# A change to a kernel

A Trainium2 kernel in raw Bass for eight cores. Each change is traced through the code before it is run; then its result is given, and at the end why.

## The inputs

From the reference program:

~~~python
D_MODEL = 1024
BATCH = 8
SEQ = 2048
DEPTH = 1
RET_HEADS = 4
RET_DK = 64
RET_DV = 128
RET_CHUNK = 128
RET_ROPE_BASE = 10000.0
SWA_HEADS = 8
SWA_KV_HEADS = 2
SWA_HEAD_DIM = 64
SWA_GROUP = SWA_HEADS // SWA_KV_HEADS
WINDOW = 128
SWA_BLOCK = WINDOW
NUM_BUCKETS = 32
MAX_DISTANCE = 128
RET_QK = RET_HEADS * RET_DK
RET_V = RET_HEADS * RET_DV
SWA_Q = SWA_HEADS * SWA_HEAD_DIM
SWA_KV = SWA_KV_HEADS * SWA_HEAD_DIM
D_MIX = RET_V + SWA_Q
SPLIT_SIZES = (RET_QK, RET_QK, RET_V, RET_V, SWA_Q, SWA_KV, SWA_KV, SWA_Q)
D_IN = sum(SPLIT_SIZES)
NORM_EPS = 1e-6
GN_EPS = 1e-5
NEG_INF = -1e30
def setup_inputs(seed: int = 0) -> dict:
    key = jax.random.key(seed)
    ks = jax.random.split(key, 9)
    f32 = jnp.float32
    x = jax.random.normal(ks[0], (BATCH, SEQ, D_MODEL), f32)
    norm_w = 1.0 + 0.02 * jax.random.normal(ks[1], (D_MODEL,), f32)
    w_in = jax.random.normal(ks[2], (D_MODEL, D_IN), f32) * D_MODEL ** -0.5
    ret_norm_w = 1.0 + 0.02 * jax.random.normal(ks[3], (RET_V,), f32)
    q_norm_w = 1.0 + 0.02 * jax.random.normal(ks[4], (SWA_HEAD_DIM,), f32)
    k_norm_w = 1.0 + 0.02 * jax.random.normal(ks[5], (SWA_HEAD_DIM,), f32)
    sinks = 0.5 * jax.random.normal(ks[6], (SWA_HEADS,), f32)
    rel_bias = 0.1 * jax.random.normal(ks[7], (NUM_BUCKETS, SWA_HEADS), f32)
    w_out = jax.random.normal(ks[8], (D_MIX, D_MODEL), f32) * D_MIX ** -0.5
    return {"x": x, "norm_w": norm_w, "w_in": w_in, "ret_norm_w": ret_norm_w,
            "q_norm_w": q_norm_w, "k_norm_w": k_norm_w, "sinks": sinks,
            "rel_bias": rel_bias, "w_out": w_out}
~~~

## The kernel

This version passes the check below. Parts that the changes do not touch are left out, as marked.

~~~python
import math
from contextlib import ExitStack
import numpy as np
import concourse.bass as bass
import concourse.mybir as mybir
from concourse.bass_utils import run_bass_kernel_spmd
F32 = mybir.dt.float32
BF16 = mybir.dt.bfloat16
AF = mybir.ActivationFunctionType
ALU = mybir.AluOpType
AX = mybir.AxisListType
D_MODEL = 1024
SEQ = 2048
NT = SEQ // 128
D_IN = 2816
N_CORES = 8
NORM_EPS = 1e-6
GN_EPS = 1e-5
C_QK, C_V, C_RG, C_SQ, C_SKV, C_SG = 0, 512, 1024, 1536, 2048, 2304
LEAD = 4
# ... lines 21 to 42 stand in the diff
    nf = np.maximum(n, 1).astype(np.float32)
    large = max_exact + (np.log(nf / np.float32(max_exact)) / np.float32(math.log(128 / max_exact))
                         * np.float32(32 - max_exact)).astype(np.int32)
    large = np.minimum(large, 31)
    return np.where(n < max_exact, n, large)
def _consts():
    c = {}
    c["ident"] = np.eye(128, dtype=np.float32)
    jj = np.arange(128)[:, None]
    ii = np.arange(128)[None, :]
    c["maskc"] = (ii >= jj).astype(np.float32)
    bk = _t5_bucket_np((127 - np.arange(256)) % 128)
    oh = np.zeros((32, 256), np.float32)
    oh[bk, np.arange(256)] = 1.0
    c["oh"] = np.tile(oh, (3, 1))
    half = 32
    inv_freq = 10000.0 ** (-np.arange(half, dtype=np.float64) / half)
    pos = np.arange(SEQ, dtype=np.float64)
    ang = pos[:, None] * inv_freq[None, :]
    h = np.arange(4, dtype=np.float64)
    gamma = 1.0 - np.exp2(-5.0 - h)
    s = np.concatenate([gamma[None, :] ** (pos[:, None] - SEQ // 2),
                        gamma[None, :] ** (SEQ // 2 - pos[:, None]) * (64.0 ** -0.5)], axis=1)
    rope = np.stack([np.cos(ang)[:, None, :] * s[:, :, None], np.sin(ang)[:, None, :] * s[:, :, None]], axis=1)
    c["rope"] = rope.reshape(SEQ, 512).astype(np.float32)
# ... lines 68 to 70 left out
def build_nc():
    nc = bass.Bass("TRN2", target_bir_lowering=False)
    def din(name, shape):
        return nc.dram_tensor(name, list(shape), F32, kind="ExternalInput").ap()
    x_d = din("x", [SEQ, D_MODEL])
    win_d = din("w_in", [D_MODEL, D_IN])
    wout_d = din("w_out", [D_MODEL, D_MODEL])
# ... lines 78 to 83 stand in the diff
            return es.enter_context(nc.sbuf_tensor("s_" + name, list(shape), dt))
        def sem(name):
            return es.enter_context(nc.semaphore(name))
        def sems(text):
            return [sem(name) for name in text.split()]
        w_in_bf = sb("w_in_bf", [128, 8, D_IN], BF16)
        w_out_bf = sb("w_out_bf", [128, 8, D_MODEL], BF16)
        par = sb("par", [128, P_N])
# ... lines 92 to 95 left out
        eps6 = sb("eps6", [128, 1])
        eps5 = sb("eps5", [128, 1])
        oh_bf = sb("oh_bf", [96, 256], BF16)
        rb3 = sb("rb3", [96, 8], BF16)
# ... lines 100 to 106 stand in the diff
        ss = [sb(f"ss{i}", [128, 4]) for i in range(2)]
        xn = [sb(f"xn{i}", [128, D_MODEL], BF16) for i in range(2)]
        xT = [sb(f"xT{i}", [128, 8, 128], BF16) for i in range(NXT)]
        t1 = sb("t1", [128, 512])
        t2 = sb("t2", [128, 512])
        qkr = [sb(f"qkr{i}", [128, 512], BF16) for i in range(5)]
        qkT = [sb(f"qkT{i}", [128, 4, 128], BF16) for i in range(5)]
        vb = [sb(f"vb{i}", [128, 512], BF16) for i in range(5)]
        gates = sb("gates", [128, 1024])
# ... lines 116 to 124 left out
        ys = sb("ys", [128, 1024])
        mixed = sb("mixed", [128, D_MODEL], BF16)
        Pff = sb("Pff", [128, 1024])
# ... lines 128 to 130 left out
        gate_r, gate_s = gates[:, 0:512], gates[:, 512:1024]
        ybuf, gs2 = ys[:, 0:512], ys[:, 512:1024]
        Pf = [Pff[:, 0:512], Pff[:, 512:1024]]
        bank = [es.enter_context(nc.psum_tensor(f"p_b{i}", [128, 512], F32)) for i in range(8)]
# ... lines 135 to 141 stand in the diff
        P_QK = [bank[0], bank[1], bank[2], bank[7]]
        P_V = [bank[5], bank[6], bank[0], bank[1]]
        P_SQ = [bank[2], bank[5], bank[6], bank[7]]
        P_SKV = [bank[0], bank[1], bank[4], bank[3]]
# ... lines 146 to 153 left out
        def b_sq(f):
            return P_SQ[f] if f < LEAD else B_SQ
        def b_skv(f):
            return P_SKV[f] if f < LEAD else B_SKV
# ... lines 158 to 169 stand in the diff
        (a_sum, a_ln, a_rs, a_vb, a_sqq, a_sqk, a_vx, a_lnq, a_rq, a_qkT, a_gr, a_gs, a_qnT, a_p, a_lng, a_gn,
         a_e, a_es) = sems(
# ... lines 172 to 182 stand in the diff
            return tile[:, :].rearrange("p (h f d) -> p h f d", h=8, f=2)
        def wait_xT(engine, t):
            if t <= LEAD:
                engine.wait_ge(v_xT, 2 * t + 2)
            else:
                engine.wait_ge(d_xT[t % 2], 16 * ((t - LEAD - 1) // 2 + 1))
        def wait_qkT(engine, t):
            if t < LEAD:
                engine.wait_ge(a_qkT, t + 1)
            else:
                engine.wait_ge(d_qkT[t % 2], 16 * ((t - LEAD) // 2 + 1))
        def wait_qnT(engine, t):
            if t < LEAD:
# ... lines 196 to 218 stand in the diff
            def load_rot(t):
# ... lines 220 to 246 stand in the diff
            def turn_qn(f):
                sp.wait_ge(v_qn, f + 1)
                sp.wait_ge(v_kn, 2 * f + 2)
                if f > LEAD + 1:
                    sp.wait_ge(p_s, n_scores(f - LEAD))
                sp.dma_start_transpose(out=qknT[f % 6][:, :, :], in_=qkn[f % 2][:, :]).then_inc(d_qnT[f % 2], 16)
            def turn_ret(t):
                sp.wait_ge(g_mr, t + 1)
                if t > 1:
                    sp.wait_ge(p_o, 2 * t - 2)
                sp.dma_start_transpose(out=mT[t % 2][:, 0:4, :], in_=mixed[:, 0:512]).then_inc(d_mTr, 16)
            def turn_swa(t):
                sp.wait_ge(v_ms, 2 * t + 2)
                if t > 1:
                    sp.wait_ge(p_o, 2 * t - 2)
                sp.dma_start_transpose(out=mT[t % 2][:, 4:8, :], in_=mixed[:, 512:1024]).then_inc(d_mTs, 16)
# ... lines 263 to 290 stand in the diff
                    turn_swa(t - 1)
                if t + 7 < NT:
                    load_x(t + 7)
                if t + 6 < NT:
                    load_rot(t + 6)
                if t + 1 < NT:
                    load_xr(t + 1)
                if f < NT:
                    turn_qk(f)
                if f + 2 < NT:
                    turn_x(f + 2)
                if t > 0:
                    store(t - 1, 0)
                turn_ret(t)
                if f < NT:
                    turn_qn(f)
                if t > 0:
                    store(t - 1, 1)
            turn_swa(NT - 1)
            store(NT - 1, 0)
            store(NT - 1, 1)
            for i in range(2 * NXR):
# ... lines 313 to 319 stand in the diff
                    pe.wait_ge(v_kn, 2)
                    pe.wait_ge(a_vx, 1)
                for c in range(8):
                    ins = pe.transpose(T_X[t][:, c * 128:(c + 1) * 128], xn[t % 2][:, c * 128:(c + 1) * 128], ident[:, :])
                ins.then_inc(p_x, 1)
            def project(t, out, c0, n, done):
# ... lines 326 to 338 stand in the diff
            def proj_qk(f):
                if f > LEAD:
                    pe.wait_ge(v_qn, f)
                project(f, b_qk(f), C_QK, 512, p_qk)
            def proj_v(f):
                if f < 2:
                    pe.wait_ge(a_e, 2)
                if f == 2 or f == 3:
                    pe.wait_ge(v_rot, f - 1)
# ... lines 348 to 353 left out
                project(f, b_v(f), C_V, 512, p_v)
            def proj_sq(f):
                if f == 0:
                    pe.wait_ge(v_rot, 3)
                if f == 1 or f == 2:
                    pe.wait_ge(a_vb, f)
                if f == 3:
                    pe.wait_ge(v_rot, 4)
                if f >= LEAD:
                    pe.wait_ge(v_rot, f + 1)
                project(f, b_sq(f), C_SQ, 512, p_sq)
            def proj_skv(f):
# ... lines 366 to 373 left out
                project(f, b_skv(f), C_SKV, 256, p_skv)
            def proj_rg(t):
# ... lines 376 to 379 left out
                project(t, B_RG, C_RG, 512, p_rg)
            def proj_sg(t):
                if t == 0:
                    pe.wait_ge(v_kn, 2 * LEAD)
                    pe.wait_ge(a_vx, LEAD)
                if t > 0:
# ... lines 386 to 392 stand in the diff
                    pe.wait_ge(a_qkT, f - 1)
                for p in range(4):
                    ins = pe.transpose(T_QK[f][:, p * 128:(p + 1) * 128], qkr[f % 5][:, p * 128:(p + 1) * 128], ident[:, :])
                ins.then_inc(p_tqk, 1)
# ... lines 397 to 407 left out
            def scores_cur(t):
# ... lines 409 to 415 left out
                if t > 1:
                    pe.wait_ge(v_ot, 2 * t - 2)
                for g in range(2):
                    score(t, 0, g, B_SC[g])
            def scores_prev(t):
                pe.wait_ge(v_ms, 2 * t)
# ... lines 422 to 432 left out
            def ret_state(t):
# ... lines 434 to 438 left out
                for p in range(2):
                    ins = pe.matmul(B_KV[:, p * 256:(p + 1) * 256], qkr[t % 5][:, 256 + p * 128:256 + (p + 1) * 128],
# ... lines 441 to 455 left out
            def attend(t):
                pe.wait_ge(g_p, n_scores(t + 1))
                if t + 1 < NT:
                    pe.wait_ge(v_T, 2 * t + 2)
                for g in range(2):
                    if g == 1 and t == 0:
                        pe.wait_ge(a_qnT, LEAD)
                    if g == 1 and t > 0:
                        pe.wait_ge(v_ot, 2 * t - 1)
# ... lines 465 to 472 left out
            def out_proj(t, hf):
                if hf == 0 and t + 1 < NT:
                    pe.wait_ge(a_p, n_scores(t + 2))
                if hf == 0 and t + 1 == NT:
                    pe.wait_ge(v_ms, 2 * NT)
                if hf == 1 and t + 1 < NT:
                    pe.wait_ge(v_sT, 2 * t + 4)
# ... lines 480 to 491 stand in the diff
                        pe.wait_ge(d_mTs, 16 * (t + 1))
                    ins = pe.matmul(B_O[hf][:, :], mT[t % 2][:, c, :], w_out_bf[:, c, hf * 512:(hf + 1) * 512],
                                    start=c == 0, stop=c == 7)
                ins.then_inc(p_o, 1)
# ... lines 496 to 498 left out
                ins = pe.matmul(B_E[i // 64][:, (i % 64) * 8:(i % 64 + 1) * 8], oh_bf[:, 127 - i:255 - i], rb3[:, :],
                                start=True, stop=True)
                if i % 64 == 63:
                    ins.then_inc(p_e, 1)
# ... lines 503 to 513 stand in the diff
                transpose_qk(f)
            for f in range(LEAD):
                proj_sq(f)
            for f in range(LEAD):
# ... lines 518 to 550 left out
        def act_program(act):
            def norm_stat(t):
                act.wait_ge(dx[t % NXS], 16 * (t // NXS + 1))
                if 1 < t < LEAD + 3:
                    act.wait_ge(p_x, t - 1)
                if t >= LEAD + 3:
                    wait_xT(act, t - 2)
                act.activation(xn[t % 2][:, :], xs[t % NXS][:, :], AF.Square,
                               accum_out=ss[t % 2][:, 0:1]).then_inc(a_sum, 1)
                act.wait_ge(a_sum, t + 1)
                if t == 0:
                    act.wait_ge(v_set, 2)
                act.activation(ss[t % 2][:, 1:2], ss[t % 2][:, 0:1], AF.Ln, bias=eps6[:, 0:1],
                               scale=1.0 / D_MODEL).then_inc(a_ln, 1)
                act.wait_ge(a_ln, t + 1)
                act.activation(ss[t % 2][:, 2:3], ss[t % 2][:, 1:2], AF.Exp, scale=-0.5).then_inc(a_rs, 1)
            def bias_exp(half):
                act.wait_ge(p_e, half + 1)
                act.wait_ge(v_mt, 7)
                act.activation(EBp[:, :, half * 64:(half + 1) * 64].rearrange("p h i -> p i h"),
                               B_E[half][:, :].rearrange("p (i h) -> p i h", h=8), AF.Exp,
                               bias=mtmp[:, 5:6], scale=1.0).then_inc(a_e, 1)
# ... lines 573 to 587 left out
            def copy_sv(f):
                if f == 0:
                    act.wait_ge(g_set, 8)
# ... lines 591 to 594 left out
            def qk_norm(f):
                act.wait_ge(v_redq, f + 1)
                act.wait_ge(v_redk, f + 1)
                act.activation(ssq[f % 5][:, 10:20], ssq[f % 5][:, 0:10], AF.Ln, bias=eps6[:, 0:1],
                               scale=1.0 / 64).then_inc(a_lnq, 1)
# ... lines 600 to 602 left out
                act.activation(ssq[f % 5][:, 20:30], ssq[f % 5][:, 10:20], AF.Exp, scale=-0.5).then_inc(a_rq, 1)
# ... lines 604 to 611 left out
            def gate_ret(t):
                act.wait_ge(p_rg, t + 1)
                if t > 0:
                    act.wait_ge(g_mr, t)
                act.activation(gate_r, B_RG[:, :], AF.Silu).then_inc(a_gr, 1)
            def gate_swa(t):
                act.wait_ge(p_sg, t + 1)
                if t > 0:
                    act.wait_ge(g_gs, 2 * t)
                act.activation(gate_s, B_SG[:, :], AF.Silu).then_inc(a_gs, 1)
            def exps(t, which):
                for g in range(2):
                    n = n_scores(t) + 2 * which + g
                    act.wait_ge(p_s, n + 1)
                    if n > 1:
                        act.wait_ge(g_p, n - 1)
                    act.activation(Pf[n % 2], (B_SP if which else B_SC)[g][:, :], AF.Exp, bias=mtmp[:, 6:7],
                                   scale=1.0).then_inc(a_p, 1)
            def gn_norm(t):
                act.wait_ge(v_ag, t + 1)
                b = bmv[t % 2]
                act.activation(b[:, 8:12], b[:, 0:8].rearrange("p (h s) -> p h s", s=2)[:, :, 1], AF.Ln,
                               bias=eps5[:, 0:1], scale=1.0).then_inc(a_lng, 1)
# ... lines 635 to 637 left out
                act.activation(b[:, 12:16], b[:, 8:12], AF.Exp, scale=-0.5).then_inc(a_gn, 1)
            norm_stat(0)
            norm_stat(1)
            act.wait_ge(v_mt, 7)
            act.activation(esink[:, :], par[:, P_SK:P_SK + 8], AF.Exp, bias=mtmp[:, 4:5], scale=1.0).then_inc(a_es, 1)
            bias_exp(0)
            bias_exp(1)
            norm_stat(2)
            norm_stat(3)
            for f in range(LEAD):
                copy_v(f)
                copy_qkT(f)
            for f in range(LEAD):
                square_q(f)
            norm_stat(4)
            square_k(0)
            copy_sv(0)
            for f in range(LEAD):
                qk_norm(f)
                if f + 1 < LEAD:
                    square_k(f + 1)
                    copy_sv(f + 1)
                if f > 0:
                    copy_qnT(f - 1)
            norm_stat(5)
            copy_qnT(3)
            for t in range(NT):
                f = t + LEAD
                exps(t, 0)
                if f < NT:
                    copy_v(f)
                if t > 0:
                    exps(t, 1)
                if f + 2 < NT:
                    norm_stat(f + 2)
                if f < NT:
                    square_q(f)
                    square_k(f)
                    copy_sv(f)
                gn_norm(t)
                if f < NT:
                    qk_norm(f)
# ... lines 680 to 691 stand in the diff
                    dve.tensor_copy(xT[t][:, hf * 4:(hf + 1) * 4, :],
                                    T_X[t][:, hf * 512:(hf + 1) * 512].rearrange("p (c t) -> p c t", c=4)).then_inc(v_xT, 1)
            def rotate(f):
# ... lines 695 to 703 stand in the diff
                    dve.wait_ge(a_lnq, f - 4)
                dve.tensor_reduce(ssq[f % 5][:, 8:10], sqj[:, 512:640].rearrange("p (h d) -> p h d", h=2), AX.X,
                                  ALU.add).then_inc(v_redk, 1)
            def sum_q(f):
# ... lines 708 to 710 left out
                dve.tensor_reduce(ssq[f % 5][:, 0:8], sqj[:, 0:512].rearrange("p (h d) -> p h d", h=8), AX.X,
                                  ALU.add).then_inc(v_redq, 1)
            def scale_qk(f):
# ... lines 714 to 719 left out
                dve.tensor_tensor(qkn[f % 2][:, 0:512].rearrange("p (h g d) -> p h g d", h=4, g=2),
                                  b_sq(f)[:, :].rearrange("p (g h d) -> p h g d", g=2, h=4), rrq, ALU.mult).then_inc(v_qn, 1)
                if f == 0:
                    dve.wait_ge(v_kwq, 2)
                for g in range(2):
                    dve.scalar_tensor_tensor(qkn[f % 2][:, 512 + g * 64:512 + (g + 1) * 64], b_skv(f)[:, g * 64:(g + 1) * 64],
                                             ssq[f % 5][:, 28 + g:29 + g], kwq_bc[:, g * 64:(g + 1) * 64],
                                             ALU.mult, ALU.mult).then_inc(v_kn, 1)
            def mask_ret(t):
# ... lines 729 to 732 left out
                for hh in range(2):
                    dve.tensor_tensor(view[:, :, hh, :], B_PS[hh][:, 0:256].rearrange("p (a i) -> p a i", a=2),
                                      par[:, P_MC:P_MC + 128].unsqueeze(1).to_broadcast([128, 2, 128]),
                                      ALU.mult).then_inc(v_sT, 1)
            def update_state(t):
# ... lines 738 to 740 left out
                for hh in range(2):
# ... lines 742 to 745 left out
                    else:
                        dve.tensor_tensor(Tst[lo:lo + 64, :, :], Tst[lo:lo + 64, :, :], kv, ALU.add).then_inc(v_T, 1)
            def state_bf(t):
                if t == 0:
                    dve.wait_ge(g_set, 8)
# ... lines 751 to 767 left out
            def normalize(t):
                dve.wait_ge(a_gn, t + 1)
                if t > 0:
                    dve.wait_ge(g_mr, t)
                for h in range(4):
                    ins = dve.tensor_scalar(ybuf[:, h * 128:(h + 1) * 128], B_PR[:, h * 128:(h + 1) * 128],
                                            bmv[t % 2][:, 2 * h:2 * h + 1], bmv[t % 2][:, 12 + h:13 + h],
                                            ALU.subtract, ALU.mult)
                ins.then_inc(v_y, 1)
            def denominators(t, g):
# ... lines 778 to 781 left out
                if t > 1:
                    dve.wait_ge(g_gs, 2 * t - 2)
                dve.tensor_tensor(den[t % 2][:, g * 4:(g + 1) * 4], out[:, :, 64], esink[:, g * 4:(g + 1) * 4],
                                  ALU.add).then_inc(v_den, 1)
                dve.wait_ge(v_den, 2 * t + g + 1)
                dve.reciprocal(den[t % 2][:, 8 + g * 4:8 + (g + 1) * 4],
                               den[t % 2][:, g * 4:(g + 1) * 4]).then_inc(v_rec, 1)
            def mix_swa(t, g):
                dve.wait_ge(g_gs, 2 * t + g + 1)
# ... lines 791 to 793 left out
                dve.tensor_tensor(mixed[:, 512 + g * 256:512 + (g + 1) * 256].rearrange("p (h d) -> p h d", h=4),
                                  out[:, :, 0:64], gs2[:, g * 256:(g + 1) * 256].rearrange("p (h d) -> p h d", h=4),
                                  ALU.mult).then_inc(v_ms, 1)
            def residual(t, hf):
                dve.wait_ge(p_o, 2 * t + hf + 1)
                dve.wait_ge(dxr[t % NXR], 16 * (t // NXR + 1))
                dve.tensor_tensor(xr[t % NXR][:, hf * 512:(hf + 1) * 512], B_O[hf][:, :],
                                  xr[t % NXR][:, hf * 512:(hf + 1) * 512], ALU.add).then_inc(v_ot, 1)
            dve.memset(eps6[:, :], NORM_EPS).then_inc(v_set, 1)
            dve.memset(eps5[:, :], GN_EPS).then_inc(v_set, 1)
            dve.wait_ge(d_ohb, 16)
            dve.tensor_copy(oh_bf[:, :], t1[0:96, 0:256]).then_inc(v_oh, 1)
            rb, res = t1[0:96, 256:264], t1[0:96, 272:280]
            dve.tensor_copy(rb3[:, :], rb).then_inc(v_rbm, 1)
            dve.wait_ge(v_rbm, 1)
            dve.tensor_tensor(res, rb, rb3[:, :], ALU.subtract).then_inc(v_rbm, 1)
# ... lines 810 to 812 left out
            dve.tensor_tensor(res, res, rbm[:, :], ALU.subtract).then_inc(v_rbm, 1)
            dve.tensor_copy(rb3[32:64, :], rbm[32:64, :]).then_inc(v_rb, 1)
            dve.wait_ge(v_rbm, 4)
            dve.tensor_copy(rb3[64:96, :], t1[64:96, 272:280]).then_inc(v_rb, 1)
            dve.wait_ge(d_par, 16)
            dve.tensor_copy(ident[:, :], par[:, P_ID:P_ID + 128]).then_inc(v_ident, 1)
            qkw = t2[:, 0:64]
            dve.tensor_tensor(qkw, par[:, P_QW:P_QW + 64], par[:, P_KW:P_KW + 64], ALU.mult).then_inc(v_qkw, 1)
            dve.wait_ge(v_qkw, 1)
            dve.tensor_reduce(mtmp[:, 0:1], qkw, AX.X, ALU.max, apply_absolute_value=True).then_inc(v_mt, 1)
            dve.tensor_reduce(mtmp[:, 1:2], par[:, P_SK:P_SK + 8], AX.X, ALU.max).then_inc(v_mt, 1)
            dve.tensor_reduce(mtmp[:, 2:3], par[:, P_RB:P_RB + 256], AX.X, ALU.max).then_inc(v_mt, 1)
            for g in range(2):
                dve.tensor_scalar(kwq_bc[:, g * 64:(g + 1) * 64], qkw, 0.125, None, ALU.mult,
                                  ALU.bypass).then_inc(v_kwq, 1)
            dve.wait_ge(v_mt, 3)
            dve.tensor_scalar(mtmp[:, 5:6], mtmp[:, 2:3], -1.0, None, ALU.mult, ALU.bypass)
            dve.scalar_tensor_tensor(mtmp[:, 3:4], mtmp[:, 0:1], 8.0, mtmp[:, 2:3], ALU.mult, ALU.add).then_inc(v_mt, 1)
            dve.wait_ge(v_mt, 4)
            dve.scalar_tensor_tensor(mtmp[:, 4:5], mtmp[:, 3:4], mtmp[:, 1:2], mtmp[:, 1:2], ALU.max,
                                     ALU.max).then_inc(v_mt, 1)
            dve.wait_ge(v_mt, 5)
# ... lines 835 to 871 stand in the diff
            scale_qk(0)
# ... lines 873 to 897 stand in the diff
                if t + 1 < NT:
                    state_bf(t)
                if f < NT:
                    sum_q(f)
                    sum_k(f)
                normalize(t)
                if t > 0:
                    residual(t - 1, 0)
# ... lines 906 to 913 stand in the diff
                denominators(t, 1)
# ... lines 915 to 935 stand in the diff
                    pool.wait_ge(p_kv, f - LEAD)
                a, b, o = halves(t1), halves(t2), halves(qkr[f % 5])
                pool.tensor_tensor(o[:, :, 0, :], a[:, :, 0, :], b[:, :, 1, :], ALU.subtract).then_inc(g_qkr, 1)
                pool.tensor_tensor(o[:, :, 1, :], a[:, :, 1, :], b[:, :, 0, :], ALU.add).then_inc(g_qkr, 1)
            def weigh_scores(t, which):
                EB = EBp if which else EBc
                if t == 0:
                    pool.wait_ge(v_ebc, 1)
                if t == 1 and which:
                    pool.wait_ge(v_ebp, 1)
                if t > 0:
                    pool.wait_ge(p_pv, 2 * t)
                for g in range(2):
                    n = n_scores(t) + 2 * which + g
                    pool.wait_ge(a_p, n + 1)
                    pool.tensor_tensor(Pbf[2 * g + which][:, :], Pf[n % 2],
                                       EB[:, g * 4:(g + 1) * 4, :].rearrange("p h i -> p (h i)"),
                                       ALU.mult).then_inc(g_p, 1)
            def mix_ret(t):
# ... lines 955 to 958 left out
                pool.tensor_tensor(mixed[:, 0:512], ybuf, gate_r, ALU.mult).then_inc(g_mr, 1)
            def gate_den(t, g):
                pool.wait_ge(v_rec, 2 * t + g + 1)
                pool.wait_ge(a_gs, t + 1)
                if t > 0:
                    pool.wait_ge(v_ms, 2 * t)
                pool.tensor_tensor(gs2[:, g * 256:(g + 1) * 256].rearrange("p (h d) -> p h d", h=4),
                                   gate_s[:, g * 256:(g + 1) * 256].rearrange("p (h d) -> p h d", h=4),
                                   den[t % 2][:, 8 + g * 4:8 + (g + 1) * 4].unsqueeze(2).to_broadcast([128, 4, 64]),
                                   ALU.mult).then_inc(g_gs, 1)
            for i in range(2):
# ... lines 970 to 1024 stand in the diff
            block.vector(dve_program)
            block.gpsimd(pool_program)
            block.sync(sp_program)
    return nc
_CONSTS = None
def kernel(x, norm_w, w_in, ret_norm_w, q_norm_w, k_norm_w, sinks, rel_bias, w_out):
    global _CONSTS
    if _CONSTS is None:
        _CONSTS = _consts()
    f = lambda a: np.ascontiguousarray(np.asarray(a, dtype=np.float32))
# ... lines 1035 to 1044 stand in the diff
    in_maps = [dict(shared, x=np.ascontiguousarray(x[i])) for i in range(N_CORES)]
    res = run_bass_kernel_spmd(nc, in_maps, core_ids=list(range(N_CORES)))
    return np.stack([np.asarray(r["out"], dtype=np.float32).reshape(SEQ, D_MODEL) for r in res.results], axis=0)
~~~

## The check

Each version is built for the chip and then run in the instruction-level simulator with its race detector on. The run must end, and the outputs must be finite and agree with the reference within bounds. A version can fail by a data race, a semaphore race, a deadlock, NaN or inf, wrong values, a read of memory that it has not written, or a refusal by the build. The simulator fills memory that was never written with NaN and refuses most reads of bytes that still belong to an earlier tile. The race detector takes semaphore waits and drains, with what follows from them, as order. Queue order serves between TensorE's matmuls and transposes, except in the row-tile case below; on another engine it does not order a compute instruction's write after an earlier compute instruction's read, whatever the distance. It also counts as data races, when nothing orders them, two engines on one PSUM bank and 32-partition quadrant, reads included; two matmuls from different row tiles of one tiling mode into one bank and quadrant; and two Pool instructions in which different Q7 cores both read or both write the same 16 partitions, the cores being counted from each operand's start partition. A wait on an engine's compute instruction covers its earlier compute instructions. Most reads of SBUF or PSUM bytes last written under another tensor's name are refused, padding included.

## Change 1, to the kernel above

~~~diff
--- before.py
+++ after.py
@@ -21,22 +21,10 @@
 NXS = 4
 NXR = 3
 NXT = 7
-P_NW, P_RW, P_QW, P_KW, P_SK, P_RB, P_ID, P_MC, P_N = 0, 8, 16, 80, 144, 152, 408, 536, 664
-W_FRONT = [(0, c0, 512, c, 2) for c0 in (C_QK, C_V, C_SQ) for c in (0, 2, 4, 6)]
-W_FRONT += [(0, C_SKV, 256, c, 4) for c in (0, 4)]
-W_GATES = [(0, c0, 512, c, 2) for c0 in (C_RG, C_SG) for c in (0, 2, 4, 6)]
-W_OUT = [(1, c0, 512, c, 2) for c0 in (0, 512) for c in (0, 2, 4, 6)]
-PIECES = W_FRONT + W_GATES + W_OUT
-N_FRONT = len(W_FRONT)
-LATE_SLOTS = (0, 1, 2, 3, 5, 6)
-def piece_slot(n):
-    return n % 10 if n < N_FRONT else LATE_SLOTS[(n - N_FRONT) % 6]
-def slot_turn(n):
-    return sum(piece_slot(m) == piece_slot(n) for m in range(n + 1))
-def casts_done(n):
-    return sum(p[4] // 2 for p in PIECES[:n + 1])
-def pieces_of(matrix, c0):
-    return [n for n, p in enumerate(PIECES) if p[0] == matrix and p[1] == c0]
+P_RW, P_QW, P_KW, P_SK, P_RB, P_ID, P_MC, P_N = 0, 4, 68, 132, 140, 396, 524, 652
+PIECES = [(C_QK, 512, c, 2) for c in (0, 2, 4, 6)] + [(c0, 512, c, 4) for c0 in (C_V, C_SQ) for c in (0, 4)]
+PIECES += [(C_SKV, 256, 0, 8)] + [(c0, 512, c, 4) for c0 in (C_RG, C_SG) for c in (0, 4)]
+NORM_V = LEAD + 2
 def _t5_bucket_np(n):
     n = np.asarray(n, dtype=np.int32)
     max_exact = 16
@@ -78,6 +66,7 @@
     par_d = din("par", [128, P_N])
     ohb_d = din("ohb", [96, 264])
     rope_d = din("rope", [SEQ, 512])
+    nwb_d = din("nwb", [128, D_MODEL])
     out_d = nc.dram_tensor("out", [SEQ, D_MODEL], F32, kind="ExternalOutput").ap()
     with ExitStack() as es:
         def sb(name, shape, dt=F32):
@@ -100,7 +89,8 @@
         rbm = sb("rbm", [96, 8], BF16)
         EBc = sb("EBc", [128, 8, 128])
         EBp = sb("EBp", [128, 8, 128])
-        st = [sb(f"st{i}", [128, D_MODEL]) for i in range(4)]
+        wr = [sb(f"wr{i}", [128, D_MODEL]) for i in range(3)]
+        nwb = sb("nwb", [128, D_MODEL])
         xs = [sb(f"xs{i}", [128, D_MODEL]) for i in range(NXS)]
         xr = [sb(f"xr{i}", [128, D_MODEL]) for i in range(NXR)]
         rt = [sb(f"rt{i}", [128, 512]) for i in range(4)]
@@ -135,7 +125,6 @@
         def bank_bf(i):
             return bank[i][:, :].bitcast(BF16)
         Tst = par[:, P_RB:P_RB + 256].rearrange("p (a e) -> p a e", a=2)
-        wslot = [st[0], st[1], st[2], st[3], xr[0], xr[1], xr[2], Pff, gates, ys]
         B_QK, B_V, B_SQ, B_SKV, B_RG, B_SG = bank[0], bank[1], bank[0], bank[1], bank[2], bank[3]
         B_SC, B_SP, B_PS = [bank[6], bank[4]], [bank[5], bank[7]], [bank[6], bank[4]]
         B_KV, B_PR, B_O, B_PV = bank[5], bank[4], [bank[7], bank[6]], [bank[5], bank[7]]
@@ -158,12 +147,14 @@
         dx = [sem(f"x_in{i}") for i in range(NXS)]
         dxr = [sem(f"x_again{i}") for i in range(NXR)]
         drt = [sem(f"rope_in{i}") for i in range(4)]
-        dw = [sem(f"weights_in{i}") for i in range(10)]
+        dw = [sem(f"weights_in{i}") for i in range(len(PIECES))]
+        dwo = [sem(f"wout_swa_in{i}") for i in range(2)]
+        dwr = [sem(f"wout_ret_in{i}") for i in range(4)]
         d_xT = [sem(f"xT_in{i}") for i in range(2)]
         d_qkT = [sem(f"qkT_in{i}") for i in range(2)]
         d_qnT = [sem(f"qnT_in{i}") for i in range(2)]
         d_mTr, d_mTs = sems("mT_ret mT_swa")
-        d_par, d_ohb = sems("par_in ohb_in")
+        d_par, d_ohb, d_nwb = sems("par_in ohb_in nwb_in")
         d_out = [sem(f"out{i}") for i in range(2 * NXR)]
         (p_e, p_x, p_qk, p_v, p_sq, p_skv, p_tqk, p_rg, p_sg, p_tqn, p_s, p_ps, p_kv, p_pr, p_pv, p_o) = sems(
             "pe_bias pe_xT pe_qk pe_v pe_sq pe_skv pe_qkT pe_rg pe_sg pe_qnT pe_s pe_ps pe_kv pe_pr pe_pv pe_o")
@@ -172,11 +163,11 @@
             "act_sum act_ln act_rs act_vb act_sqq act_sqk act_vext act_lnq act_rq act_qkT act_gr act_gs act_qnT "
             "act_P act_lng act_gn act_E act_esink")
         (v_set, v_ident, v_oh, v_rb, v_rbm, v_xT, v_rot, v_redq, v_redk, v_qn, v_kn, v_sT, v_T, v_Tb, v_bn, v_ag, v_y, v_den,
-         v_rec, v_ms, v_ot, v_qkw, v_mt, v_kwq, v_ebc, v_ebp, v_cast) = sems(
+         v_rec, v_ms, v_ot, v_qkw, v_mt, v_kwq, v_ebc, v_ebp, v_cast, v_xn, v_qkr) = sems(
             "dve_set dve_ident dve_oh dve_rb dve_rbm dve_xT dve_rot dve_redq dve_redk dve_qn dve_kn dve_sT dve_T dve_Tb dve_bn "
-            "dve_ag dve_y dve_den dve_rec dve_ms dve_ot dve_qkw dve_mt dve_kwq dve_EBc dve_EBp dve_cast")
-        g_set, g_xn, g_qkr, g_p, g_mr, g_gs, g_cast = sems(
-            "pool_set pool_xn pool_qkr pool_P pool_mr pool_gs pool_cast")
+            "dve_ag dve_y dve_den dve_rec dve_ms dve_ot dve_qkw dve_mt dve_kwq dve_EBc dve_EBp dve_cast "
+            "dve_xn dve_qkr")
+        g_set, g_xn, g_qkr, g_p, g_mr, g_gs = sems("pool_set pool_xn pool_qkr pool_P pool_mr pool_gs")
         def rot_view(table):
             return table.rearrange("p (h d) -> p h d", h=8).unsqueeze(2).to_broadcast([128, 8, 2, 32])
         def halves(tile):
@@ -196,23 +187,23 @@
                 engine.wait_ge(a_qnT, t + 1)
             else:
                 engine.wait_ge(d_qnT[t % 2], 16 * ((t - LEAD) // 2 + 1))
-        def cast_operands(n, k):
-            matrix, c0, cols, first, _ = PIECES[n]
-            c = first + k
-            out = (w_out_bf if matrix else w_in_bf)[:, c, c0:c0 + cols]
-            scale = P_RW if matrix else P_NW
-            return out, wslot[piece_slot(n)][:, k * cols:(k + 1) * cols], par[:, scale + c:scale + c + 1]
+        def wait_xn(engine, t):
+            if t < NORM_V:
+                engine.wait_ge(v_xn, t + 1)
+            else:
+                engine.wait_ge(g_xn, t - NORM_V + 1)
+        def wait_qkr(engine, f):
+            if f < LEAD:
+                engine.wait_ge(v_qkr, 2 * f + 2)
+            else:
+                engine.wait_ge(g_qkr, 2 * (f - LEAD) + 2)
         def sp_program(sp):
             def load_x(t):
                 if t >= NXS:
-                    sp.wait_ge(g_xn, t - NXS + 1)
+                    wait_xn(sp, t - NXS)
                 sp.dma_start(out=xs[t % NXS][:, :], in_=x_d[t * 128:(t + 1) * 128, :]).then_inc(dx[t % NXS], 16)
             def load_xr(t):
-                if t < NXR:
-                    last = max(n for n in range(len(PIECES)) if piece_slot(n) == 4 + t)
-                    sp.wait_ge(v_cast, casts_done(last))
-                    sp.wait_ge(g_cast, casts_done(last))
-                else:
+                if t >= NXR:
                     sp.wait_ge(d_out[2 * (t % NXR)], 16 * (t // NXR))
                     sp.wait_ge(d_out[2 * (t % NXR) + 1], 16 * (t // NXR))
                 sp.dma_start(out=xr[t % NXR][:, :], in_=x_d[t * 128:(t + 1) * 128, :]).then_inc(dxr[t % NXR], 16)
@@ -220,27 +211,21 @@
                 if t >= 4:
                     sp.wait_ge(v_rot, t - 3)
                 sp.dma_start(out=rt[t % 4][:, :], in_=rope_d[t * 128:(t + 1) * 128, :]).then_inc(drt[t % 4], 16)
-            def load_w(matrix, c0):
-                for n in pieces_of(matrix, c0):
-                    _, _, cols, first, chunks = PIECES[n]
-                    before = [m for m in range(n) if piece_slot(m) == piece_slot(n)]
-                    if before:
-                        sp.wait_ge(v_cast, casts_done(before[-1]))
-                        sp.wait_ge(g_cast, casts_done(before[-1]))
-                    src = (wout_d if matrix else win_d).rearrange("(c p) n -> p c n", p=128)
-                    sp.dma_start(out=wslot[piece_slot(n)][:, :].rearrange("p (c n) -> p c n", c=chunks),
-                                 in_=src[:, first:first + chunks, c0:c0 + cols]).then_inc(dw[piece_slot(n)], 16)
+            def load_wr(c):
+                if c >= 3:
+                    sp.wait_ge(v_cast, c - 2)
+                sp.dma_start(out=wr[c % 3][:, :], in_=wout_d[c * 128:(c + 1) * 128, :]).then_inc(dwr[c], 16)
             def store(t, hf):
                 sp.wait_ge(v_ot, 2 * t + hf + 1)
                 sp.dma_start(out=out_d[t * 128:(t + 1) * 128, hf * 512:(hf + 1) * 512],
                              in_=xr[t % NXR][:, hf * 512:(hf + 1) * 512]).then_inc(d_out[2 * (t % NXR) + hf], 16)
             def turn_x(t):
-                sp.wait_ge(g_xn, t + 1)
+                wait_xn(sp, t)
                 if t >= NXT:
                     sp.wait_ge(p_sg, t - NXT + 1)
                 sp.dma_start_transpose(out=xT[t % NXT][:, :, :], in_=xn[t % 2][:, :]).then_inc(d_xT[t % 2], 16)
             def turn_qk(f):
-                sp.wait_ge(g_qkr, 2 * f + 2)
+                wait_qkr(sp, f)
                 if f > LEAD:
                     sp.wait_ge(p_pr, f - LEAD)
                 sp.dma_start_transpose(out=qkT[f % 5][:, :, :], in_=qkr[f % 5][:, :]).then_inc(d_qkT[f % 2], 16)
@@ -263,28 +248,23 @@
             load_x(0)
             sp.dma_start(out=t1[0:96, 0:264], in_=ohb_d).then_inc(d_ohb, 16)
             sp.dma_start(out=par[:, :], in_=par_d).then_inc(d_par, 16)
+            sp.dma_start(out=nwb[:, :], in_=nwb_d).then_inc(d_nwb, 16)
             load_x(1)
-            load_w(0, C_QK)
+            load_x(2)
             load_rot(0)
-            load_x(2)
-            load_rot(1)
             load_x(3)
-            load_w(0, C_V)
-            load_rot(2)
-            load_rot(3)
-            load_w(0, C_SQ)
-            load_w(0, C_SKV)
+            for t in range(1, 4):
+                load_rot(t)
             load_x(4)
+            load_x(5)
             load_rot(4)
-            load_w(0, C_RG)
-            load_x(5)
-            load_w(0, C_SG)
             turn_x(LEAD + 1)
             load_x(6)
-            load_w(1, 0)
             load_xr(0)
+            for c in range(3):
+                load_wr(c)
             load_rot(5)
-            load_w(1, 512)
+            load_wr(3)
             for t in range(NT):
                 f = t + LEAD
                 if t > 0:
@@ -313,7 +293,7 @@
                 sp.wait_ge(d_out[i], 16 * len(range(i // 2, NT, NXR)))
         def pe_program(pe):
             def transpose_x(t):
-                pe.wait_ge(g_xn, t + 1)
+                wait_xn(pe, t)
                 if t == 2 or t == 3:
                     pe.wait_ge(v_xT, 2 * (t - 1))
                 if t == LEAD:
@@ -326,13 +306,9 @@
                 wait_xT(pe, t)
                 for c in range(8):
                     if t == 0:
-                        last = [m for m in pieces_of(0, c0) if PIECES[m][3] <= c][-1]
-                        half = PIECES[last][4] // 2
-                        k = c - PIECES[last][3]
-                        if k < half:
-                            pe.wait_ge(v_cast, casts_done(last) - half + k + 1)
-                        if k >= half:
-                            pe.wait_ge(g_cast, casts_done(last) - half + k - half + 1)
+                        for m, piece in enumerate(PIECES):
+                            if piece[0] == c0 and piece[2] == c:
+                                pe.wait_ge(dw[m], 16)
                     ins = pe.matmul(out[:, 0:n], xT[t % NXT][:, c, :], w_in_bf[:, c, c0:c0 + n],
                                     start=c == 0, stop=c == 7)
                 ins.then_inc(done, 1)
@@ -386,7 +362,7 @@
                     pe.wait_ge(a_gs, t)
                 project(t, B_SG, C_SG, 512, p_sg)
             def transpose_qk(f):
-                pe.wait_ge(g_qkr, 2 * f + 2)
+                wait_qkr(pe, f)
                 if f == 0 or f == 1:
                     pe.wait_ge(v_xT, 2 * (f + 3))
                 if f == 2 or f == 3:
@@ -480,12 +456,10 @@
                 if hf == 1 and t + 1 == NT:
                     pe.wait_ge(v_ot, 2 * t)
                 for c in range(8):
-                    if t == 0:
-                        last = [m for m in pieces_of(1, hf * 512) if PIECES[m][3] <= c][-1]
-                        if c % 2 == 0:
-                            pe.wait_ge(v_cast, casts_done(last))
-                        if c % 2 == 1:
-                            pe.wait_ge(g_cast, casts_done(last))
+                    if t == 0 and c < 4:
+                        pe.wait_ge(v_cast, c + 1)
+                    if t == 0 and c == 4:
+                        pe.wait_ge(dwo[hf], 16)
                     if c == 0:
                         pe.wait_ge(d_mTr, 16 * (t + 1))
                     if c == 4:
@@ -503,11 +477,11 @@
             pe.wait_ge(v_ident, 1)
             transpose_x(0)
             transpose_x(1)
+            transpose_x(2)
             proj_qk(0)
             proj_qk(1)
-            transpose_x(2)
+            transpose_x(3)
             proj_qk(2)
-            transpose_x(3)
             proj_qk(3)
             for f in range(LEAD):
                 proj_v(f)
@@ -680,12 +654,16 @@
                 gate_ret(t)
                 gate_swa(t)
         def dve_program(dve):
-            def cast(n):
-                half = PIECES[n][4] // 2
-                dve.wait_ge(dw[piece_slot(n)], 16 * slot_turn(n))
-                for k in range(half):
-                    out, landed, scale = cast_operands(n, k)
-                    dve.tensor_scalar(out, landed, scale, None, ALU.mult, ALU.bypass).then_inc(v_cast, 1)
+            def cast_wr(c):
+                dve.wait_ge(dwr[c], 16)
+                dve.tensor_scalar(w_out_bf[:, c, :], wr[c % 3][:, :], par[:, P_RW + c:P_RW + c + 1], None, ALU.mult,
+                                  ALU.bypass).then_inc(v_cast, 1)
+            def norm_x(t):
+                dve.wait_ge(a_rs, t + 1)
+                if t == 0:
+                    dve.wait_ge(d_nwb, 16)
+                dve.scalar_tensor_tensor(xn[t % 2][:, :], xs[t % NXS][:, :], ss[t % 2][:, 2:3], nwb[:, :], ALU.mult,
+                                         ALU.mult).then_inc(v_xn, 1)
             def copy_xT(t):
                 dve.wait_ge(p_x, t + 1)
                 for hf in range(2):
@@ -695,9 +673,15 @@
                 dve.wait_ge(p_qk, f + 1)
                 dve.wait_ge(drt[f % 4], 16 * (f // 4 + 1))
                 if f > 0:
-                    dve.wait_ge(g_qkr, 2 * f)
+                    wait_qkr(dve, f - 1)
                 dve.tensor_tensor(halves(t1), halves(b_qk(f)), rot_view(rt[f % 4][:, 0:256]), ALU.mult)
                 dve.tensor_tensor(halves(t2), halves(b_qk(f)), rot_view(rt[f % 4][:, 256:512]), ALU.mult).then_inc(v_rot, 1)
+            def rotate_early(f):
+                rotate(f)
+                dve.wait_ge(v_rot, f + 1)
+                a, b, o = halves(t1), halves(t2), halves(qkr[f % 5])
+                dve.tensor_tensor(o[:, :, 0, :], a[:, :, 0, :], b[:, :, 1, :], ALU.subtract).then_inc(v_qkr, 1)
+                dve.tensor_tensor(o[:, :, 1, :], a[:, :, 1, :], b[:, :, 0, :], ALU.add).then_inc(v_qkr, 1)
             def sum_k(f):
                 dve.wait_ge(a_sqk, f + 1)
                 if f > 4:
@@ -835,37 +819,26 @@
             dve.tensor_tensor(mtmp[:, 6:7], mtmp[:, 2:3], mtmp[:, 4:5], ALU.subtract).then_inc(v_mt, 1)
             dve.wait_ge(v_mt, 6)
             dve.tensor_scalar(mtmp[:, 4:5], mtmp[:, 4:5], -1.0, None, ALU.mult, ALU.bypass).then_inc(v_mt, 1)
-            qk, v_, sq, skv = pieces_of(0, C_QK), pieces_of(0, C_V), pieces_of(0, C_SQ), pieces_of(0, C_SKV)
-            rg, sg = pieces_of(0, C_RG), pieces_of(0, C_SG)
+            norm_x(0)
+            norm_x(1)
             copy_xT(0)
-            cast(qk[0])
+            norm_x(2)
             copy_xT(1)
-            cast(qk[1])
-            cast(qk[2])
-            cast(qk[3])
-            rotate(0)
-            rotate(1)
+            norm_x(3)
             copy_xT(2)
-            cast(v_[0])
-            cast(v_[1])
+            rotate_early(0)
             copy_xT(3)
-            rotate(2)
-            cast(v_[2])
-            cast(v_[3])
-            rotate(3)
-            cast(sq[0])
+            rotate_early(1)
             dve.wait_ge(a_e, 2)
             dve.tensor_tensor(EBc[:, :, :], EBp[:, :, :],
                               par[:, P_MC:P_MC + 128].unsqueeze(1).to_broadcast([128, 8, 128]), ALU.mult).then_inc(v_ebc, 1)
-            cast(sq[1])
+            rotate_early(2)
             dve.wait_ge(v_ebc, 1)
             dve.tensor_tensor(EBp[:, :, :], EBp[:, :, :], EBc[:, :, :], ALU.subtract).then_inc(v_ebp, 1)
-            cast(sq[2])
-            cast(sq[3])
-            cast(skv[0])
+            rotate_early(3)
             sum_q(0)
-            cast(skv[1])
             sum_q(1)
+            norm_x(4)
             sum_q(2)
             sum_q(3)
             sum_k(0)
@@ -873,25 +846,16 @@
             sum_k(1)
             scale_qk(1)
             copy_xT(LEAD)
-            cast(rg[0])
             sum_k(2)
             scale_qk(2)
-            cast(rg[1])
+            norm_x(5)
             sum_k(3)
             scale_qk(3)
-            cast(rg[2])
-            cast(rg[3])
             for t in range(NT):
                 f = t + LEAD
                 if f < NT:
                     rotate(f)
-                if t == 0:
-                    cast(sg[0])
-                    cast(sg[1])
                 mask_ret(t)
-                if t == 0:
-                    cast(sg[2])
-                    cast(sg[3])
                 if t + 1 < NT:
                     update_state(t)
                 stats(t)
@@ -906,8 +870,8 @@
                 if f < NT:
                     scale_qk(f)
                 if t == 0:
-                    for n in pieces_of(1, 0):
-                        cast(n)
+                    cast_wr(0)
+                    cast_wr(1)
                 if t > 0:
                     residual(t - 1, 1)
                 denominators(t, 0)
@@ -915,21 +879,15 @@
                 mix_swa(t, 0)
                 mix_swa(t, 1)
                 if t == 0:
-                    for n in pieces_of(1, 512):
-                        cast(n)
+                    cast_wr(2)
+                    cast_wr(3)
             residual(NT - 1, 0)
             residual(NT - 1, 1)
         def pool_program(pool):
-            def cast(n):
-                half = PIECES[n][4] // 2
-                pool.wait_ge(dw[piece_slot(n)], 16 * slot_turn(n))
-                for k in range(half, 2 * half):
-                    out, landed, scale = cast_operands(n, k)
-                    pool.tensor_scalar(out, landed, scale, 1.0, ALU.mult, ALU.mult).then_inc(g_cast, 1)
             def scale_x(t):
                 pool.wait_ge(a_rs, t + 1)
-                pool.tensor_scalar(xn[t % 2][:, :], xs[t % NXS][:, :], ss[t % 2][:, 2:3], 1.0, ALU.mult,
-                                   ALU.mult).then_inc(g_xn, 1)
+                pool.scalar_tensor_tensor(xn[t % 2][:, :], xs[t % NXS][:, :], ss[t % 2][:, 2:3], nwb[:, :], ALU.mult,
+                                          ALU.mult).then_inc(g_xn, 1)
             def rotate(f):
                 pool.wait_ge(v_rot, f + 1)
                 if f > LEAD:
@@ -970,55 +928,26 @@
                 pool.memset(Tb[i][:, :, :], 0.0).then_inc(g_set, 1)
             for i in range(6):
                 pool.memset(vext[i][:, :, :], 1.0).then_inc(g_set, 1)
-            pool.wait_ge(d_par, 16)
-            qk, v_, sq, skv = pieces_of(0, C_QK), pieces_of(0, C_V), pieces_of(0, C_SQ), pieces_of(0, C_SKV)
-            rg, sg = pieces_of(0, C_RG), pieces_of(0, C_SG)
-            scale_x(0)
-            cast(qk[0])
-            scale_x(1)
-            cast(qk[1])
-            cast(qk[2])
-            cast(qk[3])
-            rotate(0)
-            rotate(1)
-            scale_x(2)
-            cast(v_[0])
-            scale_x(3)
-            cast(v_[1])
-            cast(v_[2])
-            rotate(2)
-            cast(v_[3])
-            rotate(3)
-            for n in sq + skv:
-                cast(n)
-            scale_x(4)
-            for n in rg:
-                cast(n)
-            scale_x(5)
+            win = win_d.rearrange("(c p) n -> p c n", p=128)
+            for n, (c0, cols, first, chunks) in enumerate(PIECES):
+                pool.dma_start(out=w_in_bf[:, first:first + chunks, c0:c0 + cols],
+                               in_=win[:, first:first + chunks, c0:c0 + cols]).then_inc(dw[n], 16)
+            wout = wout_d.rearrange("(c p) n -> p c n", p=128)
+            for hf in range(2):
+                pool.dma_start(out=w_out_bf[:, 4:8, hf * 512:(hf + 1) * 512],
+                               in_=wout[:, 4:8, hf * 512:(hf + 1) * 512]).then_inc(dwo[hf], 16)
             for t in range(NT):
                 f = t + LEAD
-                if t == 0:
-                    for n in sg[0:2]:
-                        cast(n)
                 weigh_scores(t, 0)
                 if f < NT:
                     rotate(f)
-                if t == 0:
-                    for n in sg[2:4]:
-                        cast(n)
                 if t > 0:
                     weigh_scores(t, 1)
                 if f + 2 < NT:
                     scale_x(f + 2)
-                if t == 0:
-                    for n in pieces_of(1, 0):
-                        cast(n)
                 mix_ret(t)
                 gate_den(t, 0)
                 gate_den(t, 1)
-                if t == 0:
-                    for n in pieces_of(1, 512):
-                        cast(n)
         with nc.Block() as block:
             block.tensor(pe_program)
             block.scalar(act_program)
@@ -1035,10 +964,10 @@
     row = lambda a: np.broadcast_to(f(a).reshape(1, -1), (128, np.size(a)))
     x = f(x)
     par = np.concatenate([
-        f(norm_w).reshape(8, 128).T, f(ret_norm_w).reshape(4, 128).T, np.ones((128, 4), np.float32),
+        f(ret_norm_w).reshape(4, 128).T,
         row(q_norm_w), row(k_norm_w), row(sinks), row(rel_bias), _CONSTS["ident"], _CONSTS["maskc"]], axis=1)
     shared = {
-        "w_in": f(w_in), "w_out": f(w_out), "par": np.ascontiguousarray(par), "rope": _CONSTS["rope"],
+        "w_in": f(w_in), "w_out": f(w_out), "nwb": np.ascontiguousarray(row(norm_w)), "par": np.ascontiguousarray(par), "rope": _CONSTS["rope"],
         "ohb": np.ascontiguousarray(np.concatenate([_CONSTS["oh"], np.tile(f(rel_bias), (3, 1))], axis=1)),
     }
     nc = build_nc()
~~~

### Trace

1. The diff, hunk by hunk.
 - Constants: P_NW goes, `par` shrinks from 664 to 652 columns, PIECES becomes 13 bf16 pieces of w_in, NORM_V = 6.
 - New DRAM input `nwb` [128,1024]. SBUF: `st` (4 tiles) replaced by `wr` (3 tiles) and `nwb`. `wslot` goes.
 - Semaphores: `dw` one per piece, plus `dwo`, `dwr`, `d_nwb`, `v_xn`, `v_qkr`; `g_cast` goes.
 - `wait_xn`, `wait_qkr` replace waits on `g_xn`, `g_qkr`.
 - SP: weight loads go, `load_wr` comes, `load_xr` loses its cast waits.
 - PE: project waits `dw`, out_proj waits `v_cast`/`dwo`; transpose order changes.
 - DVE: `cast_wr`, `norm_x`, `rotate_early`.
 - Pool: casting DMAs of weights; `scale_x` becomes `scalar_tensor_tensor`; early rotates go.
 - Host: `par` loses norm_w, `nwb` added.

2. Column offsets. The new `par` is 4+64+64+8+256+128+128 = 652. P_RW=0, P_QW=4, P_KW=68, P_SK=132, P_RB=140, P_ID=396, P_MC=524. These match the host's concatenation. The ones for SWA channels go, matched by w_out chunks 4 to 7 being loaded unscaled.

3. Space. `st` 4×4 KiB becomes `wr` 3×4 KiB plus `nwb` 4 KiB: equal. `par` shrinks by 48 bytes. Closed.

4. Semaphore count. `dw` goes from 10 to 13, `dwo` +2, `dwr` +4, d_nwb +1, v_xn and v_qkr +2, g_cast −1: +11. Formed from the text: dx 4, dxr 3, drt 4, dw 13, dwo 2, dwr 4, d_xT/qkT/qnT 6, mT 2, three inputs, d_out 6, PE 16, ACT 18, DVE 29, Pool 6, total 116, below the 256 on the core, of which some are reserved.

5. Casting DMAs. `pool.dma_start(out=w_in_bf..., in_=win...)` goes float32 to bf16. The Trainium skill's DMA page ties cast to SWDGE, issued from GpSimd, so the engine is legal. Shapes: [128, chunks, cols] on both sides, last dim contiguous. Descriptors: 128 partitions × 8 chunks = 1024 rows for SKV, 64 per engine. The carveout overflow warning names too many Pool descriptors; no count near a limit can be derived, as 15 DMAs have at most 1024 rows each. Coverage: QK has chunks 0,2,4,6 by two; V, SQ, RG, SG have 0 and 4 by four; SKV all eight. Every w_in column group is written. RG and SG are 512 wide, SG ending at 2816.

6. PE waits. In project at t = 0, chunk c waits `dw[m]` where piece[2]==c. Chunks 1,3 follow chunk 0,2's wait on PE. Each `dw` has one DMA, so 16 is unambiguous. Does f=0 come first for each projection? The shown text runs proj_qk(0) first; the other groups loop from 0. In out_proj, c<4 at t=0 waits v_cast ≥ c+1, c==4 waits dwo[hf]; chunks 5 to 7 lie in that DMA. v_cast increments in order of DVE casts 0..3, so c+1 covers row c entirely, both column halves.

7. Does out_proj(0,0) deadlock against cast_wr(2), cast_wr(3)? They come after mix_swa(0,1) in DVE's t=0 body. out_proj(0,0) waits a_p ≥ n_scores(2), i.e. scores of t=1, and mTs from v_ms ≥ 2. Its place in the PE loop is left out; before, pieces_of(1,512) sat at that same DVE spot and hf=0 pieces earlier. Now hf=0 needs c=2,3, cast after mix_swa(0,1). DVE reaches them provided mix_swa(0,*) does not need out_proj(0). It already needed mix_swa(0,1) for c≥4 through d_mTs (v_ms ≥ 2). So the wait adds only two casts that need dwr[2], dwr[3]. dwr[3] needs v_cast ≥ 1 (cast 0, earlier on DVE).

8. SP order. load_wr(3) sits before the loop and waits v_cast ≥ 1, i.e. cast_wr(0) in DVE t=0, after scale_qk(4). Does scale_qk(4) or anything before it on DVE need an SP action issued after load_wr(3)? SP's first trip issues load_x(7), load_rot(6), load_xr(1), turn_qk(4), turn_x(6), turn_ret(0), turn_qn(4). DVE before cast_wr(0): rotate(4) needs rt 4 (load_rot(4) issued) and p_qk 5, proj_qk(4), whose wait_xT at t=4 uses v_xT. mask_ret(0), update_state(0), stats, state_bf, sum_q(4), sum_k(4), normalize(0), scale_qk(4). These rest on projections 4 and retention at 0, which uses qkT of t<LEAD from a_qkT. The xT of 5 is issued by turn_x(5) earlier. ACT's norm_stat(6), between exps(0,0) and square_q(4), needs x 6: load_x(6) precedes load_wr(3), and waits wait_xn(2), v_xn 3. norm_stat(6) at t=6 < 7 waits p_x ≥ 5, transpose_x(4). Closed. ACT's norm_stat(6) also comes before square_q(4); no wait on SP later items. Before, load_w(1,512) on slots also waited for casts late in DVE, of the same position or earlier, which agrees.
 load_rot(5) waits v_rot ≥ 2. load_xr(0) waits nothing; xr[0] is fresh now.

9. turn_x(5) waits v_xn ≥ 6, norm_x(5), after scale_qk(2) on DVE. Does norm_x(5) need anything from SP after turn_x(5)? x 5 was loaded before turn_x; load_x(5) waits v_xn ≥ 2; load_x(4) v_xn ≥ 1. ACT norm_stat(5) waits p_x ≥ 4 and stands after qk_norm(0..3), copy_qnT(0..2). qk_norm(3) needs v_redk ≥ 4, sum_k(3), which on DVE comes after norm_x(5). So norm_x(5) waits a_rs ≥ 6, from ACT norm_stat(5), placed after `qk_norm(f)` for f = 3; qk_norm(3) waits `v_redk, f + 1` = 4, produced by sum_k(3), queued on DVE behind norm_x(5).

10. Test that cycle against exact order. ACT text: norm_stat(4), square_k(0), copy_sv(0), `for f in range(LEAD): qk_norm(f) ...`, then `norm_stat(5)`, `copy_qnT(3)`. DVE text: `sum_k(2) scale_qk(2) norm_x(5) sum_k(3) scale_qk(3)`. Is any ACT line left out between those calls? The text from `norm_stat(0)` to the loop is printed whole, and `act.wait_ge(v_redk, f + 1)` is printed in qk_norm. v_redk gets one increment per sum_k; before norm_x(5) sum_k ran for 0,1,2, so v_redk = 3. qk_norm(3) waits for 4. ACT never reaches norm_stat(5), a_rs never gets past 5, and norm_x(5)'s `dve.wait_ge(a_rs, t + 1)` = 6 never passes. In the old code scale_x(5) sat on Pool, so DVE could go on to sum_k(3); that independence is lost. Are engine queues in order? The skill's PSUM page states ScalarE and VectorE queues are strict FIFO, so sum_k(3) cannot overtake.

11. Other early items: norm_x(4) stands after sum_q(1) and needs a_rs ≥ 5. ACT norm_stat(4) comes before square_k(0) and after square_q(0..3). square_q(2), (3) may wait on sums of sqj; its lines are left out. ssq and sqj share: if square_q(f) waited v_redq ≥ f, square_q(3) would need sum_q(2), behind norm_x(4). That wait is unseen and not needed for the finding.

12. Could a race come first? xn[t%2] overwritten by norm_x(2) needs transpose_x(0) done: norm_stat(2) waits p_x ≥ 1 and a_rs passes it on. t1/t2 in rotate_early: rotate(f) waits v_qkr ≥ 2f, covering reads of t1 and t2. First t1 write after the rb3 reads: those reads feed v_rb/p_e chains, and p_qk comes after PE bias work. The Pool `scalar_tensor_tensor` reads nwb, whose DMA is covered through v_xn and later chains. The targets of load_wr(0) to load_wr(2) and of the first three load_xr are fresh, and load_wr(3) waits v_cast ≥ 1. No race is certain here.

13. Weighing. The cycle ACT qk_norm(3) → DVE sum_k(3) → DVE norm_x(5) → ACT norm_stat(5) → ACT qk_norm(3) is printed in full and holds on every schedule. PE and SP then stall behind turn_x(5) and the missing qknT. The forecast is a hang in the opening, before any output is stored.

Verdict before the run: it deadlocks (chance of passing: 3 in 100).

### Result

The version was refused by the build.

~~~text
ValueError: I-4296: Engine Pool is invalid for TensorScalarPtr instruction. Must be DVE. A scalar_tensor_tensor runs only on the Vector engine (DVE), and the compiler refuses the program. Use nc.vector.scalar_tensor_tensor
  line 973, in kernel: nc = build_nc()
  line 955, in build_nc: block.gpsimd(pool_program)
  line 947, in pool_program: scale_x(f + 2)
  line 889, in scale_x: pool.scalar_tensor_tensor(xn[t % 2][:, :], xs[t % NXS][:, :], ss[t % 2][:, 2:3], nwb[:, :], ALU.mult,
~~~

## Trying a fix

The build refuses `pool.scalar_tensor_tensor` in `scale_x`, line 889, reached from `scale_x(f + 2)` at line 947: the message allows that instruction on DVE only. The change set it off by replacing Pool's `tensor_scalar`. The norm weight must stay, so Pool needs two legal multiplies and a semaphore between them; scaling `xs` in place keeps float32. Behind it lie opening cycles. Steps 9 and 10 give one: `norm_x(5)` precedes `sum_k(3)`. Likewise, ACT runs `square_q(3)` before `norm_stat(4)`, and the single `sqj` likely makes it wait for `sum_q(2)`, which stands behind `norm_x(4)`. Each `norm_x` must follow the sums its statistic needs; placing `norm_x(5)` after `scale_qk(3)` also frees PE work waiting for `v_kn` 8.

~~~diff
--- before.py
+++ after.py
@@ -168,5 +168,5 @@
             "dve_ag dve_y dve_den dve_rec dve_ms dve_ot dve_qkw dve_mt dve_kwq dve_EBc dve_EBp dve_cast "
             "dve_xn dve_qkr")
-        g_set, g_xn, g_qkr, g_p, g_mr, g_gs = sems("pool_set pool_xn pool_qkr pool_P pool_mr pool_gs")
+        g_set, g_xn, g_qkr, g_p, g_mr, g_gs, g_xw = sems("pool_set pool_xn pool_qkr pool_P pool_mr pool_gs pool_xw")
         def rot_view(table):
             return table.rearrange("p (h d) -> p h d", h=8).unsqueeze(2).to_broadcast([128, 8, 2, 32])
@@ -839,7 +839,7 @@
             sum_q(0)
             sum_q(1)
-            norm_x(4)
             sum_q(2)
             sum_q(3)
+            norm_x(4)
             sum_k(0)
             scale_qk(0)
@@ -849,7 +849,7 @@
             sum_k(2)
             scale_qk(2)
-            norm_x(5)
             sum_k(3)
             scale_qk(3)
+            norm_x(5)
             for t in range(NT):
                 f = t + LEAD
@@ -887,6 +887,8 @@
             def scale_x(t):
                 pool.wait_ge(a_rs, t + 1)
-                pool.scalar_tensor_tensor(xn[t % 2][:, :], xs[t % NXS][:, :], ss[t % 2][:, 2:3], nwb[:, :], ALU.mult,
-                                          ALU.mult).then_inc(g_xn, 1)
+                pool.tensor_tensor(xs[t % NXS][:, :], xs[t % NXS][:, :], nwb[:, :], ALU.mult).then_inc(g_xw, 1)
+                pool.wait_ge(g_xw, t - NORM_V + 1)
+                pool.tensor_scalar(xn[t % 2][:, :], xs[t % NXS][:, :], ss[t % 2][:, 2:3], 1.0, ALU.mult,
+                                   ALU.mult).then_inc(g_xn, 1)
             def rotate(f):
                 pool.wait_ge(v_rot, f + 1)
~~~

Both Pool instructions are forms that the passing kernel already used there. `a_rs` puts ACT's read of `xs` before the in-place write, `g_xw` orders the two multiplies, and `g_xn` still frees `xs` after both. One semaphore makes 117; no space is added. `norm_x(4)` and `norm_x(5)` now follow their statistics' needs, and `turn_x(5)` can pass. The remaining risk is in left-out PE and ACT waits, or in a bank order changed by the earlier transposes. Chance of passing: 77 in 100.

The patched version passed the check.

The run confirms, in the simulator and not on a chip, that the patch cures the refusal: Pool keeps `scale_x` with both factors, the per-row scale and the norm weight. It gives up the single Pool pass for two with a wait, and the early slots of `norm_x(4)` and `norm_x(5)`. No run tested either move alone; the first rests on a guess at left-out lines of `square_q`. Placing `norm_x(4)` after `sum_q(2)` would meet that guess already. For `norm_x(5)`, the printed cycle asks only for a place behind `sum_k(3)`; putting it behind `scale_qk(3)` as well rests on PE lines that are left out.

## Why change 1 failed

The rule that decides the case is the message's own: a `scalar_tensor_tensor` exists on the Vector engine only. The builder applies it while `pool_program` is traced, on the first trip of the loop (t = 0, f = 4). The earlier kernel was safe because its `scale_x` needed only a per-partition scalar, with norm_w folded into the weights.

On a chip. The build refuses this version, so no program exists and nothing reaches a chip.

The trace in hindsight. Step 12 went wrong. It wrote "The Pool `scalar_tensor_tensor` reads nwb, whose DMA is covered through v_xn and later chains", and so checked the ordering of the operand but assumed that Pool has the instruction. Step 1 had listed the replacement, and step 5 had tested engine legality only for the casting DMAs. Each printed `scalar_tensor_tensor` of the earlier kernel is a `dve.` call, a reason to question the new Pool one. A build refusal also precedes any run, so the verdict named an outcome that this version never reached.

The cycle of steps 9 and 10 holds on the printed lines, but no run showed it: the refusal came first, and the patched version has `norm_x(5)` behind `sum_k(3)` and `scale_qk(3)`. Step 11 named the possible cycle at `norm_x(4)` and left it open; the patched version moves that call too. The semaphore total of 116 in step 4 recounts correctly.

To carry over. When a change swaps a Pool instruction for another form, such as `tensor_scalar` for `scalar_tensor_tensor`, check first that Pool has that instruction, before any ordering of its operands. When work moves between in-order engines, also compare its place with the waits of the engine that feeds it.
